# A change to a kernel

A Trainium2 kernel in raw Bass. Each change is traced through the code before it is run; then its result is given, and at the end why.

## The inputs

From the reference program:

~~~python
D_MODEL = 1024
BATCH = 1
SEQ = 512
DEPTH = 2
DEC_BATCH = 8
DEC_SEQ = 1
PAST_LEN = 1024
PAGE_SIZE = 128
N_EVEN = (DEPTH + 1) // 2
N_ODD = DEPTH // 2
D_FF = 2816
EPS = 1e-6
CONV_CH = D_MODEL // 2
CONV_W = 31
SB_HEADS = 8
SB_HEAD_DIM = (D_MODEL // 2) // SB_HEADS
SB_QBLOCK = 128
SB_BIAS_INIT = -8.0
M_D_INNER = 2 * D_MODEL
M_HEAD_DIM = 64
M_HEADS = M_D_INNER // M_HEAD_DIM
M_GROUPS = 4
M_HPG = M_HEADS // M_GROUPS
M_D_STATE = 128
M_CONV_W = 4
M_CONV_DIM = M_D_INNER + 2 * M_GROUPS * M_D_STATE
M_CHUNK = 128
M_IN = M_D_INNER + M_CONV_DIM + M_HEADS
AB_IN = 2 * CONV_CH + 3 * SB_HEADS * SB_HEAD_DIM
AB_MIX = CONV_CH + SB_HEADS * SB_HEAD_DIM
kernel_name = 'stickbreak_conformer_mamba2_hybrid_step'
F32 = jnp.float32
~~~

The reference program's inputs, by name, type and shape:

~~~text
x_prompt: float32 [1, 512, 1024]
x_sample: float32 [8, 1, 1024]
cache_sb_k: float32 [1, 80, 128, 8, 64]
cache_sb_v: float32 [1, 80, 128, 8, 64]
state_conv_a: float32 [1, 8, 30, 512]
state_mamba_conv: float32 [1, 8, 3, 3072]
state_ssm: float32 [1, 8, 32, 64, 128]
page_table: int32 [8, 8]
ffn1_norm: float32 [2, 1024]
ffn1_gate: float32 [2, 1024, 2816]
ffn1_up: float32 [2, 1024, 2816]
ffn1_down: float32 [2, 2816, 1024]
mix_norm: float32 [2, 1024]
ffn2_norm: float32 [2, 1024]
ffn2_gate: float32 [2, 1024, 2816]
ffn2_up: float32 [2, 1024, 2816]
ffn2_down: float32 [2, 2816, 1024]
final_norm: float32 [1024]
ab_in_proj: float32 [1, 1024, 2560]
conv_a_w: float32 [1, 31, 512]
conv_a_b: float32 [1, 512]
conv_a_ln_g: float32 [1, 512]
conv_a_ln_b: float32 [1, 512]
sb_beta_bias: float32 [1, 8]
ab_out_proj: float32 [1, 1024, 1024]
m_in_proj: float32 [1, 1024, 5152]
m_conv_w: float32 [1, 4, 3072]
m_conv_b: float32 [1, 3072]
m_dt_bias: float32 [1, 32]
m_A_log: float32 [1, 32]
m_D: float32 [1, 32]
m_norm: float32 [1, 2048]
m_out_proj: float32 [1, 2048, 1024]
~~~

## The kernel

This version passes the check below. Parts that the changes do not touch are left out, as marked.

~~~python
from contextlib import ExitStack
import concourse.bass as bass
from concourse import mybir
F32 = mybir.dt.float32
F32R = mybir.dt.float32r
I32 = mybir.dt.int32
ALU = mybir.AluOpType
ACT = mybir.ActivationFunctionType
AX = mybir.AxisListType
P = 128
class Chain:
    def __init__(self, eng, sem):
# ... lines 13 to 17 left out
def bass_trunk(nc, d, o):
    _, T, DM = d["x_prompt"].shape
    B = d["x_sample"].shape[0]
    NT = T + B
    H2 = NT // 2
    KB = DM // P
# ... lines 24 to 28 left out
    NTT = T // P
# ... lines 30 to 32 left out
    _, NPHYS, PAGE, NH, DH = d["cache_sb_k"].shape
    HD = NH * DH
    NPG = d["page_table"].shape[1]
    MH = d["m_A_log"].shape[1]
    MDI = d["m_norm"].shape[1]
    MP, MN = d["state_ssm"].shape[3:]
    MCW, MCD = d["m_conv_w"].shape[1:]
    MG = (MCD - MDI) // (2 * MN)
    HPG = MH // MG
    GB = MDI // MG // P
    EPS = 1e-6
    assert PAGE == P and MN == P and HD == CCH == 4 * P and GB == 4 and MP == DH == 64 and KB == 8 and H2 % 2 == 0
# ... lines 45 to 53 stand in the diff
    N_F = [2 * 0, NS_FFN + NS_A, 2 * NS_FFN + NS_A, 3 * NS_FFN + NS_A + NS_M]
    N_A = NS_FFN
    N_M = 3 * NS_FFN + NS_A
    N_END = 4 * NS_FFN + NS_A + NS_M
    FFN_W = [("ffn1", 0), ("ffn2", 0), ("ffn1", 1), ("ffn2", 1)]
    with ExitStack() as top:
        def sb_in(stack, name, shape, dt=F32):
            return stack.enter_context(nc.sbuf_tensor(name, shape, dt))
# ... lines 62 to 65 left out
        xT = sb("xT", [P, KB, NT])
        hh = sb("hh", [P, KB, NT], F32R)
        hl = sb("hl", [P, KB, NT], F32R)
        raw = sb("raw", [P, 2, 2048])
        wh = sb("wh", [P, 2, 2048], F32R)
        wl = sb("wl", [P, 2, 2048], F32R)
# ... lines 72 to 78 left out
        vec = sb("vec", [P, NV1])
        cwv = sb("cwv", [P, CW * CB])
        mwv = sb("mwv", [P, MCW * MCD // P])
        V_NORM = {("ffn1", 0): 0, ("ffn1", 1): KB, ("mix", 0): 2 * KB, ("mix", 1): 3 * KB,
                  ("ffn2", 0): 4 * KB, ("ffn2", 1): 5 * KB, ("final", 0): 6 * KB}
        V_CB, V_LG, V_LB = 7 * KB, 7 * KB + CB, 7 * KB + 2 * CB
        V_MB = 7 * KB + 3 * CB
        V_MN = V_MB + MCD // P
        PS = top.enter_context(nc.psum_tensor("PS", [P, 8, 512], F32))
# ... lines 88 to 90 left out
        w_ready = sem("w_ready")
        w_used = sem("w_used")
# ... lines 93 to 160 left out
        def split_hi(act, n, p, half, cols=2048):
            act.wait_ge(landed[p], 32 * half + 32)
            act.wait_ge(w_used, n + 1)
            act.activation(wh[:, p, 0:cols], raw[:, p, 0:cols], ACT.Copy).then_inc(w_hi, 1)
        def split_lo(dve, n, p, cols=2048):
            dve.wait_ge(w_hi, n + 1)
            dve.tensor_tensor(wl[:, p, 0:cols], raw[:, p, 0:cols], wh[:, p, 0:cols].bitcast(F32),
                              ALU.subtract).then_inc(w_ready, 1)
        def hi_static(act, n):
            if n < N_END:
                split_hi(act, n, n % 2, n // 2, slot_cols(n))
        def lo_static(dve, n):
            if n < N_END:
                split_lo(dve, n, n % 2, slot_cols(n))
        def slot_cols(n):
            return sum(a.shape[1] * a.shape[2] for a, _ in slot_parts(n))
        def mm3(pe, outs, w, k0, nk, rh, rl, m=P, before=None):
            ins = None
            for k in range(nk):
                if before:
                    before(k)
                c = w(k)
                for a, (x, y) in enumerate(((wh, rh), (wh, rl), (wl, rh))):
                    for half, out in enumerate(outs):
                        ins = pe.matmul(out, x[:, k0, c:c + m], y[:, k, half * H2:(half + 1) * H2],
                                        start=k == 0 and a == 0, stop=k == nk - 1 and a == 2)
            return ins
        def halves2(ap):
# ... lines 189 to 194 stand in the diff
        rstd = sb("rstd", [P, NT])
# ... lines 196 to 206 left out
        def norm_sum(pool, i, j):
            pool.wait_ge(norm_acc, i * (KB + 1) + 1 + j)
            pool.tensor_tensor(sqr[:, :], xT[:, j, :], xT[:, j, :], ALU.mult).then_inc(norm_sq, 1)
            pool.wait_ge(norm_sq, i * KB + 1 + j)
            pool.tensor_tensor(ssum[:, :], ssum[:, :], sqr[:, :], ALU.add).then_inc(norm_acc, 1)
        def norm_split_hi(act, col, j):
            act.activation(hh[:, j, :], xT[:, j, :], ACT.Copy, scale=vec[:, bass.ds(col + j, 1)]).then_inc(norm_hi, 1)
        def norm_split_lo(dve, i, col, j):
            dve.wait_ge(norm_hi, i * KB + 1 + j)
            dve.scalar_tensor_tensor(out=hl[:, j, :], in0=xT[:, j, :], scalar=vec[:, bass.ds(col + j, 1)],
                                     in1=hh[:, j, :].bitcast(F32), op0=ALU.mult, op1=ALU.subtract)\
                .then_inc(norm_lo, 1)
# ... lines 219 to 239 left out
        def stage_setup(st):
# ... lines 241 to 262 left out
            def _(sp):
# ... lines 264 to 268 left out
            def _(pool):
# ... lines 270 to 280 left out
            def _(pe):
# ... lines 282 to 309 left out
            def _(dve):
# ... lines 311 to 343 left out
            def _(act):
# ... lines 345 to 382 left out
        KH = KB // 2
        A11, A12, A21, A22 = (slice(i * KH * P, (i + 1) * KH * P) for i in range(4))
        S1, S2, S4 = (slice(i * KH * P, (i + 1) * KH * P) for i in range(3))
        def stage_ffn(f):
# ... lines 387 to 389 left out
            with ExitStack() as st:
# ... lines 391 to 456 left out
                def ahead(kind, part, t, u, n):
                    if isinstance(t, int):
                        return slot_cols(n + 1 + 2 * t)
                    return 2048 if kind == "f" else FPARTS[part][1] * P
# ... lines 461 to 474 left out
                def _(sp):
# ... lines 476 to 500 left out
                def _(pool):
# ... lines 502 to 507 left out
                def _(act):
                    for phase in phases:
# ... lines 510 to 565 left out
                        def token_mix(u):
# ... lines 567 to 569 left out
                            for k in ks:
                                if u == 1 and k % 2 == 1:
                                    act.wait_ge(slot_out, S0 + 3)
                                act.activation(xw[k % 2][:, 0:2, :], halves(xT[:, k, :]), ACT.Copy,
                                               scale=vec[:, fw + k:fw + k + 1])
                                act.activation(xw[k % 2][:, 2:4, :], halves(xT[:, KH + k, :]), ACT.Copy,
                                               scale=vec[:, fw + KH + k:fw + KH + k + 1]).then_inc(t_act, 1)
# ... lines 577 to 590 left out
                    if f == 3:
# ... lines 592 to 596 left out
                        for t in (2, 3):
                            act.activation(yout[:, t, 0:DM - P], yout[:, t, 0:DM - P], ACT.Copy,
                                           scale=rstd[:, t:t + 1]).then_inc(turn_act, 1)
                        act.wait_ge(turn_tr, TR + KB)
                        act.activation(yout[0:B, NTT, 0:DM - P], yout[0:B, NTT, 0:DM - P], ACT.Copy,
                                       scale=rstd[0:B, NTT:NTT + 1])
                        act.activation(yout[0:B, NTT, lastk], PS[0:B, tok_bank(KB - 1) + 1, 0:P], ACT.Copy,
                                       scale=rstd[0:B, NTT:NTT + 1]).then_inc(turn_act, 1)
# ... lines 605 to 850 left out
        def stage_a():
# ... lines 852 to 864 left out
            with ExitStack() as st:
# ... lines 866 to 927 left out
                def between(i):
                    return [i - QS] if i in (QS, QS + 1) else []
# ... lines 930 to 1219 left out
                def _(act):
# ... lines 1221 to 1326 left out
                def _(dve):
                    ch = Chain(dve, S["d_chain"])
# ... lines 1329 to 1488 left out
                    for i in range(4):
# ... lines 1490 to 1492 left out
                        for j in range(2):
                            if j == 0:
                                dve.wait_ge(S["u0_mm"], KS + i + 1)
                            else:
                                dve.wait_ge(w_used, n + 3)
                            k = 2 * i + j
                            free = S[f"u{j}_free"]
                            dve.tensor_tensor(halves(xT[:, k, :]), halves(xT[:, k, :]), PS[:, 2 * j:2 * j + 2, 0:H2],
                                              ALU.add).then_inc(free, 1)
                    for k in range(KB):
                        dve.wait_ge(S[f"u{k % 2}_free"], KS + k // 2 + 1)
                        norm_split_lo(dve, 2, V_NORM[FFN_W[1]], k)
        def stage_m():
            N0 = N_M
            MT = MCW - 1
            NBX = MCD // P
            GC = GB * P
            TAIL = MT + B
            NR = 4
            NX = GB + 2
            FAR = -1.0e30
# ... lines 1514 to 1519 stand in the diff
                cbT = sb_in(st, "cbT", [P, NTT, P])
                dec = sb_in(st, "dec", [P, 2, T])
                cdec = sb_in(st, "cdec", [P, 2, T - P])
                grs = sb_in(st, "grs", [P, NT])
# ... lines 1524 to 1529 left out
                bsr = sb_in(st, "bsr", [B, 2 * MN])
                xdt = sb_in(st, "xdt", [P, GB, B])
                ysm = sb_in(st, "ysm", [P, GB, B])
                exs = sb_in(st, "exs", [P, GB, 2 * B])
                dtT = dec[:, :, :].rearrange("p a c -> p (a c)")[0:MH, 0:NT]
                daT = cdec[:, :, :].rearrange("p a c -> p (a c)")[0:MH, 0:NT]
# ... lines 1536 to 1546 left out
                etot = sb_in(st, "etot", [P, NTT, MH])
                wend = sb_in(st, "wend", [P, NTT, MH])
                causal = btok[:, 0, :]
                hout = sqr[:, 0:GB * MN].rearrange("p (j n) -> p j n", j=GB)
# ... lines 1551 to 1561 stand in the diff
                         "xdt_done ms0 ms1 ms2 ms3 ms_new ms_prod ms_y ms_st0 ms_st1 ms_st2 ms_st3 ysq_done yms_done "
                         "ysd_done yh_done yl_done gated ho_tr ho_cp ho_st t_tr t_cp uo_mm x_final").split()
                S = SM
                S.update({n: sem("m_" + n) for n in names})
                def o_slot(g, q):
                    return M_SLOT[("out", g, q)]
                def table_units(g):
                    return [("z", g, q, j) for q in range(2 if g + 1 < MG else 1) for j in range(2)]
# ... lines 1570 to 1574 left out
                    return None if k is None else ("z", g, 1, k)
                def slot_of(unit):
# ... lines 1577 to 1583 stand in the diff
                def conv_block(g, k):
# ... lines 1585 to 1590 stand in the diff
                def _(sp):
                    sp.wait_ge(w_used, N0 + 2)
# ... lines 1593 to 1596 left out
                    sp.dma_start(o[10][0, :, 0:MT - 1, :], d["state_mamba_conv"][0][:, 1:MT, :]).then_inc(stored, 16)
# ... lines 1598 to 1611 left out
                    def ahead(n):
                        load_static(sp, N0 + n + 2)
# ... lines 1614 to 1617 left out
                    def next_state(k):
                        sp.wait_ge(S["ms_new"], k + 1)
                        if k % B == 2:
                            load_rows(k // B, 3)
                        sp.dma_start(ssm(o[11][0, k % B], k // B), ms_b[:, k % NR, :, :])\
                            .then_inc(S[f"ms_st{k % NR}"], 16)
# ... lines 1624 to 1631 stand in the diff
                        sp.dma_start(brow[g].rearrange("(b n) -> b n", b=B), bsr[:, :]).then_inc(S["bs_st"], 16)
# ... lines 1633 to 1652 stand in the diff
                            k += 1
                        sp.wait_ge(S["ho_cp"], g + 1)
                        sp.dma_start(ssm(o[6][0, 0], g), hout[:, :, :]).then_inc(S["ho_st"], 16)
# ... lines 1656 to 1658 left out
                    sp.dma_start(o[5][0, 0], ttail[0:MT, :]).then_inc(stored, 16)
                    sp.dma_start(o[10][0, :, MT - 1, :], ttail[MT:TAIL, :]).then_inc(stored, 16)
                    n_stores[0] += 2
                @block.gpsimd
                def _(pool):
                    pool.wait_ge(w_used, N0 + 2)
                    pool.memset(causal[:, :], 0.0).then_inc(S["masks"], 1)
                    pool.memset(xraw[:, :, 0:MT], 0.0).then_inc(S["masks"], 1)
# ... lines 1667 to 1683 left out
                    for k in range(MG * B):
# ... lines 1685 to 1696 left out
                        pool.tensor_tensor(s, s, t, ALU.add).then_inc(S["ms_new"], 1)
                        pool.wait_ge(S["ms_new"], k + 1)
                        pool.tensor_tensor(t, s, cc, ALU.mult).then_inc(S["ms_prod"], 1)
                    pool.wait_ge(S["ho_st"], 16 * MG)
                    norm_zero(pool, 5)
                    for j in range(KB):
                        pool.wait_ge(S["x_final"], j + 1)
                        norm_sum(pool, 5, j)
                @block.tensor
                def _(pe):
# ... lines 1707 to 1712 left out
                    def project(unit):
                        n, j = slot_of(unit), unit[3]
                        if j == 0:
                            pe.wait_ge(w_ready, N0 + n + 3)
                        if frees(n, j) >= 1:
                            pe.wait_ge(S[f"u{j}_free"], frees(n, j))
                        ins = mm3(pe, [PS[:, 2 * j + h, 0:H2] for h in range(2)], lambda k: (j * KB + k) * P,
                                  (N0 + n) % 2, KB, hh, hl)
# ... lines 1721 to 1727 stand in the diff
                    r = B * MT
# ... lines 1729 to 1747 left out
                    pe.matmul(PS[:, 5, 0:NTT * MH], ident[:, P - 1:P].to_broadcast([P, P]),
                              ttok[:, 1, :, :].rearrange("p t h -> p (t h)"), start=True, stop=True)\
                        .then_inc(S["tot"], 1)
# ... lines 1751 to 1768 stand in the diff
                            pe.wait_ge(S["dec_exp"], i - 1)
# ... lines 1770 to 1789 left out
                    for g in range(MG):
                        xc = xcs[:, g % 2, :, :]
                        units = table_units(g)
                        def between(k):
                            if k < len(units):
                                project(units[k])
# ... lines 1796 to 1802 left out
                        def sample_rows():
                            pe.wait_ge(S["silu_done"], NX * (g + 1))
                            if g >= 1:
                                pe.wait_ge(S["dec_exp"], g * HPG)
                            else:
                                pe.wait_ge(S["tot"], 2)
                            for j in range(2):
                                ins = pe.transpose(PS[0:B, 4, j * MN:(j + 1) * MN], xc[:, GB + j, T:NT], ident[:, :])
                            pe.wait_ge(S["smp_exp"], 1)
                            for j in range(GB):
                                ins = expand(PS[:, 4, 2 * MN + j * 2 * B:2 * MN + (j + 1) * 2 * B], g * HPG + 2 * j,
                                             smp[:, :])
                            ins.then_inc(S["exs_mm"], 1)
                        def chunk_state(t):
# ... lines 1817 to 1819 left out
                            pe.matmul(PS[:, 6 + t % 2, 0:GC], btok[:, t, :], dtxe[:, t % 2, :], start=True,
                                      stop=True).then_inc(S["s_mm"], 1)
# ... lines 1822 to 1832 stand in the diff
                            pe.wait_ge(S["ho_cp"], g)
# ... lines 1834 to 1839 left out
                        for t in range(NTT):
                            ins = pe.matmul(PS[:, 7, t * P:(t + 1) * P], xc[:, GB, t * P:(t + 1) * P],
                                            xc[:, GB + 1, t * P:(t + 1) * P], start=True, stop=True)
                        ins.then_inc(S["cb_mm"], 1)
# ... lines 1844 to 1864 stand in the diff
                            if hd + 2 < HPG:
# ... lines 1866 to 1905 left out
                def _(act):
                    def first(unit):
# ... lines 1908 to 1910 left out
                        if kind == "x":
                            k = 2 * q + j
                            cb = conv_block(g, k)
                            act.wait_ge(S[f"u{j}_free"], frees(slot_of(unit), j) + 1)
                            act.activation(tails[:, cb, :], xraw[:, j, T:T + TAIL], ACT.Copy)
                            act.activation(xcs[:, g % 2, k, 0:T], xraw[:, j, 0:T], ACT.Identity,
                                           scale=mwv[:, cb:cb + 1], bias=vec[:, V_MB + cb:V_MB + cb + 1])\
                                .then_inc(S["tap0"], 1)
                    def silu(unit):
# ... lines 1920 to 1922 left out
                        for k in (2 * q, 2 * q + 1):
                            if kind == "z":
                                act.wait_ge(S[f"u{k % 2}_free"], frees(slot_of(unit), k % 2) + 1)
                                act.activation(zs[:, k, :], zs[:, k, :], ACT.Silu).then_inc(S["z_done"], 1)
                            else:
                                act.wait_ge(S["conv_done"], g * NX + k + 1)
                                act.activation(xcs[:, g % 2, k, :], xcs[:, g % 2, k, :], ACT.Silu)\
                                    .then_inc(S["silu_done"], 1)
                    def both(unit):
                        first(unit)
                        silu(unit)
                    hi_static(act, N0 + 1)
# ... lines 1935 to 1941 stand in the diff
                    act.wait_ge(S["dt"], 3)
                    act.activation(dtT[:, :], dtT[:, :], ACT.Ln, bias=1.0).then_inc(S["dt"], 1)
                    act.wait_ge(S["dt"], 6)
                    act.activation(smp[:, B:2 * B], daT[:, T:NT], ACT.Exp).then_inc(S["smp_exp"], 1)
# ... lines 1946 to 1951 left out
                    act.activation(etot[:, :, :].rearrange("p t h -> p (t h)"), PS[:, 5, 0:NTT * MH], ACT.Exp,
                                   scale=-1.0).then_inc(S["tot"], 1)
# ... lines 1954 to 1958 left out
                    def group_root(g):
                        act.wait_ge(S["yms_done"], g + 1)
                        act.activation(halves(sdev[:, :]), PS[:, 6:8, 0:H2], ACT.Sqrt, bias=epst[:, 0:1])\
                            .then_inc(S["ysd_done"], 1)
                    for g in range(MG):
                        units = table_units(g)
# ... lines 1965 to 1989 stand in the diff
                            if i >= 2:
# ... lines 1991 to 2014 left out
                        if g >= 1:
                            act.wait_ge(S["ho_st"], 16 * g)
# ... lines 2017 to 2024 left out
                        act.activation(zs[:, :, T:NT], xcs[:, g % 2, 0:GB, T:NT], ACT.Square)\
                            .then_inc(S["ysq_done"], 1)
                        if last[0] == "x":
# ... lines 2028 to 2034 stand in the diff
                        else:
                            group_root(g)
                            for q in range(2):
                                hi_static(act, N0 + o_slot(g, q) + 1)
                        if g == MG - 1:
                            for k in range(KB):
                                act.wait_ge(S["x_final"], k + 1)
                                norm_split_hi(act, V_NORM[FFN_W[3]], k)
                @block.vector
                def _(dve):
                    ch = Chain(dve, S["d_chain"])
                    def evacuate(unit):
# ... lines 2047 to 2051 left out
                        else:
                            dve.wait_ge(w_used, N0 + n + 3)
                        ps = PS[:, 2 * j:2 * j + 2, 0:H2]
                        free = S[f"u{j}_free"]
# ... lines 2056 to 2062 left out
                        dve.tensor_tensor(halves(x[:, MT:MT + NT]), ps, halves(rstd[:, :]), ALU.mult).then_inc(free, 1)
                    def conv(unit):
# ... lines 2065 to 2071 left out
                        dve.wait_ge(S[f"u{j}_free"], frees(slot_of(unit), j) + 1)
# ... lines 2073 to 2077 left out
                        dve.wait_ge(S["tap0"], g * NX + k + 1)
                        for w in range(1, MCW):
                            ins = dve.scalar_tensor_tensor(out=out[:, 0:T], in0=x[:, w:w + T], scalar=tap(w),
                                                           in1=out[:, 0:T], op0=ALU.mult, op1=ALU.add)
                            if w < MCW - 1:
                                ch(ins)
                        ins.then_inc(S["conv_done"], 1)
# ... lines 2085 to 2092 stand in the diff
                        dve.tensor_copy(mst[:, i * 12:(i + 1) * 12, :],
                                        PS[:, 6 + i, 0:12 * r].rearrange("p (c r) -> p c r", c=12))\
# ... lines 2095 to 2100 left out
                    dve.scalar_tensor_tensor(out=dtT[:, :], in0=daT[:, :], scalar=0.0, in1=dtT[:, :], op0=ALU.max,
                                             op1=ALU.add).then_inc(S["dt"], 1)
# ... lines 2103 to 2138 left out
                    dve.tensor_copy(dcol[:, :], PS[:, 6, 0:MH // 2]).then_inc(S["dcol_in"], 1)
# ... lines 2140 to 2144 left out
                    dve.tensor_tensor(wend[:, :, :], ttok[:, 1, :, :],
                                      PS[:, 5, 0:NTT * MH].rearrange("p (t h) -> p t h", t=NTT),
                                      ALU.subtract).then_inc(S["tot"], 1)
# ... lines 2148 to 2157 left out
                    dve.wait_ge(S["tot"], 7)
# ... lines 2159 to 2188 stand in the diff
                        hs = slice(g * HPG, (g + 1) * HPG)
                        def between(k):
                            if k < len(units):
                                evacuate(units[k])
# ... lines 2193 to 2201 left out
                        def state(t):
                            i = g * NTT + t
                            dve.wait_ge(S["s_mm"], i + 1)
                            if t == 0:
                                dve.tensor_copy(hT[:, 0, :], PS[:, 6, 0:GC]).then_inc(S["s_done"], 1)
# ... lines 2207 to 2212 left out
                        def sample_y(b):
                            k = g * B + b
                            dve.wait_ge(S["ms_prod"], k + 1)
                            dve.tensor_reduce(ysm[:, :, b], ms_t[:, k % 2, :, :], AX.X, ALU.add)\
                                .then_inc(S["ms_y"], 1)
# ... lines 2218 to 2247 stand in the diff
                            dve.scalar_tensor_tensor(out=xc[:, pair, 0:T], in0=xc[:, pair, 0:T],
                                                     scalar=dcol[:, g * GB + pair:g * GB + pair + 1],
                                                     in1=PS[:, 7, :], op0=ALU.mult, op1=ALU.add)\
# ... lines 2251 to 2256 left out
                        def decays(hd):
# ... lines 2258 to 2260 left out
                                              cbT[:, :, :].rearrange("p t c -> p (t c)"), ALU.mult)
                            dve.wait_ge(S["exp_bc"], i + 1)
# ... lines 2263 to 2268 stand in the diff
                            if hd % 2 == 1:
                                pair_y(hd // 2)
                            if hd % 2 == 0 and hd >= 2 and (g < MG - 1 or hd <= 4):
# ... lines 2272 to 2299 left out
                            conv(last)
# ... lines 2301 to 2308 stand in the diff
                        add_out(MG - 1, q)
                    norm_split_lo(dve, 5, V_NORM[FFN_W[3]], KB - 1)
        with ExitStack() as first:
# ... lines 2312 to 2318 left out
def kernel(**inputs):
# ... lines 2320 to 2331 left out
    b, ts, _ = s["x_sample"]
    ne, _, _, nh, dh = s["cache_sb_k"]
    no, _, mh, mp, mn = s["state_ssm"]
# ... lines 2335 to 2339 left out
    outs = [nc.dram_tensor(f"out_{i}_dram", sh, _mybir.dt.float32, kind="ExternalOutput").ap()
# ... lines 2341 to 2344 left out
~~~

## The check

Each version is built for the chip and then run in the instruction-level simulator with its race detector on. The run must end, and the outputs must be finite and agree with the reference within bounds. A version can fail by a data race, a semaphore race, a deadlock, NaN or inf, wrong values, a read of memory that it has not written, or a refusal by the build. The simulator fills memory that was never written with NaN and refuses most reads of bytes that still belong to an earlier tile. The race detector takes semaphore waits and drains, with what follows from them, as order. Queue order serves between TensorE's matmuls and transposes, except in the row-tile case below; on another engine it does not order a compute instruction's write after an earlier compute instruction's read, whatever the distance. It also counts as data races, when nothing orders them, two engines on one PSUM bank and 32-partition quadrant, reads included; two matmuls from different row tiles of one tiling mode into one bank and quadrant; and two Pool instructions in which different Q7 cores both read or both write the same 16 partitions, the cores being counted from each operand's start partition. A wait on an engine's compute instruction covers its earlier compute instructions. Most reads of SBUF or PSUM bytes last written under another tensor's name are refused, padding included.

## Change 1, to the kernel above

~~~diff
--- before.py
+++ after.py
@@ -45,9 +45,10 @@
     NS_FFN = NF + len(FPARTS) * KB
     NS_A = 10 + 4
     M_ORDER = [("dt", 0, 0)] + [("x", 0, q) for q in range(3)]
-    for g in range(MG):
-        M_ORDER += [("z", g, 0)] + [("out", g - 1, q) for q in range(2) if g >= 1] + [("z", g, 1)]
-        M_ORDER += [("x", g + 1, q) for q in range(3) if g + 1 < MG]
+    M_ORDER += [("z", 0, q) for q in range(2)]
+    for g in range(1, MG):
+        M_ORDER += [("x", g, q) for q in range(3)] + [("z", g, 0), ("out", g - 1, 0)]
+        M_ORDER += [("z", g, 1), ("out", g - 1, 1)] if g < MG - 1 else [("out", g - 1, 1), ("z", g, 1)]
     M_ORDER += [("out", MG - 1, q) for q in range(2)]
     M_SLOT = {unit: n for n, unit in enumerate(M_ORDER)}
     NS_M = len(M_ORDER)
@@ -189,6 +190,9 @@
             return ap.rearrange("p u (h c) -> p (u h) c", h=2)
         def halves(ap):
             return ap.rearrange("p (h c) -> p h c", h=2)
+        with ExitStack() as rounded:
+            ssumR = sb_in(rounded, "ssumR", [P, NT], F32R)
+            sqrR = sb_in(rounded, "sqrR", [P, NT], F32R)
         ssum = sb("ssum", [P, NT])
         sqr = sb("sqr", [P, NT])
         sdev = sb("sdev", [P, NT])
@@ -1514,6 +1518,8 @@
             with ExitStack() as st:
                 zs = sb_in(st, "zs", [P, GB, NT])
                 xraw = sb_in(st, "xraw", [P, 2, MT + NT])
+                with ExitStack() as rounded:
+                    xcsR = sb_in(rounded, "xcsR", [P, 2, NX, NT], F32R)
                 xcs = sb_in(st, "xcs", [P, 2, NX, NT])
                 dtxe = sb_in(st, "dtxe", [P, 2, GC])
                 btok = sb_in(st, "btok", [P, NTT, MN])
@@ -1551,11 +1557,10 @@
                 flat = xcs[:, 1, :, :].rearrange("p a c -> p (a c)")
                 strows = flat[0:B * MT, 0:MCD]
                 ttail = xcs[:, 0, :, :].rearrange("p a c -> p (a c)")[0:TAIL, 0:MCD]
-                with ExitStack() as scan:
-                    dtx = sb_in(scan, "dtx", [P, NTT, GC])
-                    hT = sb_in(scan, "hT", [P, NTT, GC])
-                yh = sb_in(st, "yh", [P, GB, NT], F32R)
-                yl = sb_in(st, "yl", [P, GB, NT], F32R)
+                with ExitStack() as rounded:
+                    dtxR = sb_in(rounded, "dtxR", [P, 2, NT], F32R)
+                dtx = sb_in(st, "dtx", [P, NTT, GC])
+                hT = sb_in(st, "hT", [P, NTT, GC])
                 names = ("st_in masks st_step u0_mm u0_free u1_free d_chain g_chain dt exa acs_done smp_exp tot dcol_in "
                          "tap0 conv_done silu_done z_done xt_tr dtx_done bt_tr bt_cp cb_mm cb_done s_mm s_done "
                          "head_bc rows_hl win_in dec_exp exp_bc cdec_c y_mm y_done exs_mm exs_cp bs_st bcs_in0 bcs_in1 bcs_in2 "
@@ -1577,7 +1582,7 @@
                     kind, g, q, _ = unit
                     return M_SLOT[(kind, g, q)]
                 def frees(n, j, turn=0):
-                    return (1 - j if n >= 1 else 0) + max(n - 1, 0) + turn \
+                    return (j if n >= 1 else 0) + max(n - 1, 0) + turn \
                         + sum(1 for g in range(MG) for q in range(2) if o_slot(g, q) < n)
                 def u0s(n):
                     return sum(1 for kind, _, _ in M_ORDER[:n] if kind in ("x", "z"))
@@ -1585,6 +1590,12 @@
                     return g * GB + k if k < GB else MDI // P + g + (k - GB) * MG
                 def ssm(ap, g):
                     return ap[g * HPG:(g + 1) * HPG].rearrange("h q n -> (h q) n").rearrange("(j p) n -> p j n", p=P)
+                def y_high(g, k):
+                    if k < 2:
+                        return xcsR[:, g % 2, GB + k, :]
+                    return (ssumR, sqrR)[k - 2][:, :] if g < MG - 1 else dtxR[:, k - 2, :]
+                def y_low(g, k):
+                    return xcsR[:, g % 2, k, :]
                 byh = lambda a: a.rearrange("p (h q) -> p h q", h=HPG)
                 perh = lambda a: a.rearrange("p (h a) -> p h a", a=1).to_broadcast([P, HPG, MP])
                 @block.sync
@@ -1624,8 +1635,12 @@
                         if k + NR - 1 < MG * B:
                             load_state(k + NR - 1)
                     for g in range(MG):
-                        units = [unit for unit in table_units(g) if unit[3] == 0]
-                        ahead(slot_of(units[0]))
+                        k = g * B
+                        def states(upto):
+                            for i in range(k, g * B + upto):
+                                next_state(i)
+                            return g * B + upto
+                        ahead(M_SLOT[("z", g, 0)])
                         if g >= 1:
                             ahead(o_slot(g - 1, 0))
                         sp.wait_ge(S["exs_cp"], g + 1)
@@ -1633,20 +1648,15 @@
                         sp.wait_ge(S["bs_st"], 16 * (g + 1))
                         for j in range(3):
                             load_rows(g, j)
-                        k = g * B
+                        if g < MG - 1:
+                            ahead(M_SLOT[("z", g, 1)])
                         if g >= 1:
+                            k = states(3)
                             ahead(o_slot(g - 1, 1))
-                            for _ in range(3):
-                                next_state(k)
-                                k += 1
-                        for unit in units[1:]:
-                            ahead(slot_of(unit))
                         for hd in range(HPG):
                             unit = head_unit(g, hd)
                             if unit and unit[3] == 0:
-                                while k < g * B + (min(5 + hd // 2, B) if g >= 1 else hd):
-                                    next_state(k)
-                                    k += 1
+                                k = states(min(6 + hd // 2, B) if g >= 1 else hd)
                                 ahead(slot_of(unit))
                         while k < (g + 1) * B:
                             next_state(k)
@@ -1721,7 +1731,7 @@
                         ins.then_inc(S["u0_mm"] if j == 0 else w_used, 1)
                     pe.wait_ge(w_ready, N0 + 3)
                     pe.wait_ge(slot_out, 3 * NS_FFN + 1)
-                    mm3(pe, [PS[0:MH, h, 0:H2] for h in range(2)], lambda k: k * MH, N0 % 2, KB, hh, hl, m=MH,
+                    mm3(pe, [PS[0:MH, 2 + h, 0:H2] for h in range(2)], lambda k: k * MH, N0 % 2, KB, hh, hl, m=MH,
                         before=wait_h(pe, 4)).then_inc(w_used, 1)
                     norm_mean(pe, 4, 4)
                     pe.wait_ge(S["st_in"], 64)
@@ -1751,18 +1761,27 @@
                     project(("x", 0, 1, 1))
                     project(("x", 0, 2, 0))
                     project(("x", 0, 2, 1))
-                    def project_out(g, q):
+                    def out_piece(g, q, j):
                         def yl_in(k):
                             pe.wait_ge(S["yl_done"], g * GB + k + 1)
                         n = o_slot(g, q)
-                        pe.wait_ge(w_ready, N0 + n + 3)
+                        if j == 0:
+                            pe.wait_ge(w_ready, N0 + n + 3)
+                        pe.wait_ge(S[f"u{j % 2}_free"], frees(n, j % 2, j // 2))
+                        b = 2 * (j % 2)
+                        p = (N0 + n) % 2
+                        for k in range(GB):
+                            if q == 0 and j == 0:
+                                yl_in(k)
+                            c = slice((k * 4 + j) * P, (k * 4 + j + 1) * P)
+                            for i, (w, y) in enumerate(((wh, y_high), (wh, y_low), (wl, y_high))):
+                                for h in range(2):
+                                    ins = pe.matmul(PS[:, b + h, 0:H2], w[:, p, c], y(g, k)[:, h * H2:(h + 1) * H2],
+                                                    start=k == 0 and i == 0, stop=k == GB - 1 and i == 2)
+                        ins.then_inc(S["uo_mm"] if j < 3 else w_used, 1)
+                    def project_out(g, q):
                         for j in range(4):
-                            pe.wait_ge(S[f"u{j % 2}_free"], frees(n, j % 2, j // 2))
-                            b = 2 * (j % 2)
-                            ins = mm3(pe, [PS[:, b + h, 0:H2] for h in range(2)],
-                                      lambda k: (k * 4 + j) * P, (N0 + n) % 2, GB, yh, yl,
-                                      before=yl_in if q == 0 and j == 0 else None)
-                            ins.then_inc(S["uo_mm"] if j < 3 else w_used, 1)
+                            out_piece(g, q, j)
                     def head_bc(g, hd):
                         i = g * HPG + hd
                         if hd >= 2:
@@ -1822,11 +1841,19 @@
                         between(0)
                         if g >= 1:
                             group_mean(g - 1)
-                        sample_rows()
+                            sample_rows()
                         between(1)
                         if g >= 1:
-                            for q in range(2):
-                                project_out(g - 1, q)
+                            project_out(g - 1, 0)
+                            between(2)
+                            between(3)
+                        else:
+                            sample_rows()
+                        def cover(j):
+                            if g >= 1:
+                                out_piece(g - 1, 1, j)
+                            elif j < 2:
+                                between(2 + j)
                         pe.wait_ge(S["silu_done"], NX * (g + 1))
                         if g >= 1:
                             pe.wait_ge(S["ysd_done"], g)
@@ -1844,21 +1871,23 @@
                         pe.wait_ge(S["exs_cp"], g + 1)
                         x_tokens(0)
                         x_tokens(1)
-                        between(2)
+                        cover(0)
                         pe.wait_ge(S["bt_cp"], g + 1)
                         chunk_state(0)
                         pe.wait_ge(S["cb_done"], g + 1)
                         chunk_state(1)
                         x_tokens(2)
                         x_tokens(3)
-                        between(3)
+                        cover(1)
                         pe.wait_ge(S["dtx_done"], (g + 1) * NTT)
                         head_bc(g, 0)
                         head_bc(g, 1)
                         chunk_state(2)
                         chunk_state(3)
+                        cover(2)
                         pe.wait_ge(S["s_done"], (g + 1) * NTT - 1)
                         exp_bc(g, 0)
+                        cover(3)
                         pe.wait_ge(S["s_done"], (g + 1) * NTT)
                         for hd in range(HPG):
                             i = g * HPG + hd
@@ -1935,7 +1964,7 @@
                     norm_root(act, 4, 4)
                     act.wait_ge(S["st_in"], 64)
                     act.activation(hvec[:, 3:4], hvec[:, 1:2], ACT.Exp).then_inc(S["exa"], 1)
-                    act.wait_ge(S["u0_free"], 1)
+                    act.wait_ge(S["u1_free"], 1)
                     act.activation(daT[:, :], daT[:, :], ACT.Identity, bias=hvec[:, 0:1]).then_inc(S["dt"], 1)
                     act.wait_ge(S["dt"], 2)
                     act.activation(dtT[:, :], dtT[:, :], ACT.Exp).then_inc(S["dt"], 1)
@@ -1965,25 +1994,34 @@
                         both(units[0])
                         if g >= 1:
                             group_root(g - 1)
-                        act.wait_ge(S["exs_mm"], g + 1)
+                        def sample_copy():
+                            act.wait_ge(S["exs_mm"], g + 1)
+                            if g >= 1:
+                                act.wait_ge(S["bs_st"], 16 * g)
+                                act.wait_ge(S["ms_new"], g * B)
+                            act.activation(exs[:, :, :], PS[:, 4, 2 * MN:2 * MN + GB * 2 * B]
+                                           .rearrange("p (j c) -> p j c", j=GB), ACT.Copy)
+                            act.activation(bsr[:, :], PS[0:B, 4, 0:2 * MN], ACT.Copy).then_inc(S["exs_cp"], 1)
                         if g >= 1:
-                            act.wait_ge(S["bs_st"], 16 * g)
-                            act.wait_ge(S["ms_new"], g * B)
-                        act.activation(exs[:, :, :], PS[:, 4, 2 * MN:2 * MN + GB * 2 * B]
-                                       .rearrange("p (j c) -> p j c", j=GB), ACT.Copy)
-                        act.activation(bsr[:, :], PS[0:B, 4, 0:2 * MN], ACT.Copy).then_inc(S["exs_cp"], 1)
+                            sample_copy()
                         both(units[1])
                         if g >= 1:
-                            for q in range(2):
-                                hi_static(act, N0 + o_slot(g - 1, q) + 1)
+                            hi_static(act, N0 + o_slot(g - 1, 0) + 1)
+                            for unit in units[2:]:
+                                both(unit)
+                        else:
+                            sample_copy()
                         act.wait_ge(S["bt_tr"], g + 1)
                         act.activation(btok[:, :, :], PS[:, 6, :].rearrange("p (t n) -> p t n", t=NTT), ACT.Copy)\
                             .then_inc(S["bt_cp"], 1)
                         act.wait_ge(S["cb_mm"], g + 1)
                         act.activation(cbT[:, :, :], PS[:, 7, :].rearrange("p (t c) -> p t c", t=NTT), ACT.Copy)\
                             .then_inc(S["cb_done"], 1)
-                        for unit in units[2:]:
-                            both(unit)
+                        if g >= 1:
+                            hi_static(act, N0 + o_slot(g - 1, 1) + 1)
+                        else:
+                            for unit in units[2:]:
+                                both(unit)
                         def decays(hd):
                             i = g * HPG + hd
                             act.wait_ge(S["head_bc"], i + 1)
@@ -2028,7 +2066,9 @@
                             first(last)
                         for k in range(GB):
                             c = V_MN + g * GB + k
-                            act.activation(yh[:, k, :], xcs[:, g % 2, k, :], ACT.Copy, scale=vec[:, c:c + 1])\
+                            if k == 3 and g < MG - 1:
+                                act.wait_ge(S["ho_st"], 16 * (g + 1))
+                            act.activation(y_high(g, k), xcs[:, g % 2, k, :], ACT.Copy, scale=vec[:, c:c + 1])\
                                 .then_inc(S["yh_done"], 1)
                         if last[0] == "x":
                             silu(last)
@@ -2085,8 +2125,8 @@
                     lo_static(dve, N0 + 1)
                     norm_rstd(dve, 4)
                     dve.wait_ge(w_used, N0 + 3)
-                    dve.tensor_tensor(halves(daT[:, :]), PS[0:MH, 0:2, 0:H2], halves(rstd[0:MH, :]), ALU.mult)\
-                        .then_inc(S["u0_free"], 1)
+                    dve.tensor_tensor(halves(daT[:, :]), PS[0:MH, 2:4, 0:H2], halves(rstd[0:MH, :]), ALU.mult)\
+                        .then_inc(S["u1_free"], 1)
                     r = B * MT
                     for i in range(2):
                         dve.wait_ge(S["st_step"], 1)
@@ -2159,30 +2199,31 @@
                     def group_rstd(g):
                         dve.wait_ge(S["ysd_done"], g + 1)
                         ch(dve.reciprocal(grs[:, :], sdev[:, :]))
-                    def add_out(g, q, then={}):
+                    def add_piece(g, q, j):
                         n = o_slot(g, q)
-                        lo_static(dve, N0 + n + 1)
+                        if j == 0:
+                            lo_static(dve, N0 + n + 1)
+                        if j < 3:
+                            dve.wait_ge(S["uo_mm"], 6 * g + 3 * q + j + 1)
+                        else:
+                            dve.wait_ge(w_used, N0 + n + 3)
+                        k = 4 * q + j
+                        b = 2 * (j % 2)
+                        free, cnt = S[f"u{j % 2}_free"], frees(n, j % 2, j // 2) + 1
+                        tmp = xraw[:, j % 2, MT:MT + NT]
+                        dve.tensor_tensor(halves(tmp), PS[:, b:b + 2, 0:H2], halves(grs[:, :]), ALU.mult)\
+                            .then_inc(free, 1)
+                        dve.wait_ge(free, cnt)
+                        ins = dve.tensor_tensor(xT[:, k, :], xT[:, k, :], tmp, ALU.add)
+                        if g < MG - 1:
+                            ch(ins)
+                            return
+                        ins.then_inc(S["x_final"], 1)
+                        if k >= 1:
+                            norm_split_lo(dve, 5, V_NORM[FFN_W[3]], k - 1)
+                    def add_out(g, q):
                         for j in range(4):
-                            if j < 3:
-                                dve.wait_ge(S["uo_mm"], 6 * g + 3 * q + j + 1)
-                            else:
-                                dve.wait_ge(w_used, N0 + n + 3)
-                            k = 4 * q + j
-                            b = 2 * (j % 2)
-                            free, cnt = S[f"u{j % 2}_free"], frees(n, j % 2, j // 2) + 1
-                            tmp = xraw[:, j % 2, MT:MT + NT]
-                            dve.tensor_tensor(halves(tmp), PS[:, b:b + 2, 0:H2], halves(grs[:, :]), ALU.mult)\
-                                .then_inc(free, 1)
-                            dve.wait_ge(free, cnt)
-                            ins = dve.tensor_tensor(xT[:, k, :], xT[:, k, :], tmp, ALU.add)
-                            if g < MG - 1:
-                                ch(ins)
-                                if j in then:
-                                    then[j]()
-                                continue
-                            ins.then_inc(S["x_final"], 1)
-                            if k >= 1:
-                                norm_split_lo(dve, 5, V_NORM[FFN_W[3]], k - 1)
+                            add_piece(g, q, j)
                     for g in range(MG):
                         xc = xcs[:, g % 2, :, :]
                         units = table_units(g)
@@ -2218,30 +2259,48 @@
                         between(0)
                         if g >= 1:
                             group_rstd(g - 1)
-                        dve.wait_ge(S["exs_cp"], g + 1)
-                        dve.tensor_tensor(xdt[:, :, :], xc[:, 0:GB, T:NT], exs[:, :, 0:B], ALU.mult)\
-                            .then_inc(S["xdt_done"], 1)
+                        def sample_dt():
+                            dve.wait_ge(S["exs_cp"], g + 1)
+                            dve.tensor_tensor(xdt[:, :, :], xc[:, 0:GB, T:NT], exs[:, :, 0:B], ALU.mult)\
+                                .then_inc(S["xdt_done"], 1)
+                        def cover(j):
+                            if g >= 1:
+                                add_piece(g - 1, 1, j)
+                                if g < MG - 1:
+                                    sample_y(4 + j)
+                                else:
+                                    sample_y(2 + j)
+                            elif j < 2:
+                                between(2 + j)
+                        if g >= 1:
+                            sample_dt()
                         between(1)
                         if g >= 1:
-                            add_out(g - 1, 0, {3: lambda: sample_y(0)})
-                            add_out(g - 1, 1, {0: lambda: sample_y(1), 2: lambda: sample_y(2),
-                                               3: lambda: sample_y(3)})
+                            for j in range(4):
+                                add_piece(g - 1, 0, j)
+                                if j % 2 == 1:
+                                    sample_y(j // 2)
+                            if g < MG - 1:
+                                between(2)
+                                sample_y(2)
+                                between(3)
+                                sample_y(3)
+                        else:
+                            sample_dt()
                         dt_x(0)
                         dt_x(1)
-                        between(2)
+                        cover(0)
                         state(0)
                         dt_x(2)
                         state(1)
                         dt_x(3)
-                        between(3)
+                        cover(1)
                         state(2)
                         state(3)
-                        early = 1
-                        if g >= 1:
-                            sample_y(4)
-                            early = 5
-                        else:
+                        cover(2)
+                        if g == 0:
                             sample_y(0)
+                        early = 1 if g == 0 else B if g < MG - 1 else 6
                         dve.wait_ge(S["cb_done"], g + 1)
                         def pair_y(pair):
                             dve.wait_ge(S["y_mm"], g * HPG + 2 * pair + 2)
@@ -2263,6 +2322,7 @@
                             dve.tensor_tensor(cdec[:, i % 2, :], xc[:, GB + 1, P:T], PS[:, 6, 0:T - P],
                                               ALU.mult).then_inc(S["cdec_c"], 1)
                         decays(0)
+                        cover(3)
                         for hd in range(HPG):
                             if hd + 1 < HPG:
                                 decays(hd + 1)
@@ -2301,8 +2361,8 @@
                         for k in range(GB):
                             dve.wait_ge(S["yh_done"], g * GB + k + 1)
                             c = V_MN + g * GB + k
-                            dve.scalar_tensor_tensor(out=yl[:, k, :], in0=xc[:, k, :], scalar=vec[:, c:c + 1],
-                                                     in1=yh[:, k, :].bitcast(F32), op0=ALU.mult, op1=ALU.subtract)\
+                            dve.scalar_tensor_tensor(out=y_low(g, k), in0=xc[:, k, :], scalar=vec[:, c:c + 1],
+                                                     in1=y_high(g, k).bitcast(F32), op0=ALU.mult, op1=ALU.subtract)\
                                 .then_inc(S["yl_done"], 1)
                     group_rstd(MG - 1)
                     for q in range(2):
~~~

### Trace

1. Hunks in order.
 - M_ORDER: new slot order.
 - ssumR and sqrR: F32R names over ssum and sqr.
 - xcsR: the same over xcs.
 - yh and yl removed; dtxR laid over dtx; dtx and hT now belong to `st`.
 - `frees`: `(1 - j)` becomes `j`.
 - y_high and y_low: new places for the split y.
 - SP: `ahead` and `states` reordered.
 - PE: dt moves to banks 2-3; `out_piece`; sample_rows, between and cover reordered.
 - ACT: waits u1_free; sample_copy and hi_static moved; an ho_st wait before k == 3.
 - DVE: dt evacuation from banks 2-3 increments u1_free; `add_piece`; cover; `early`; y_low.

2. Slot order. M_ORDER is dt, x0 ×3, z00, z01, then x1 ×3, z10, out00, z11, out01, and so on; for g=3 it is x3 ×3, z30, out20, out21, z31, out30, out31. The length is 1+12+8+8 = 29, as before. PE at g=0 issues between(0), between(1), then cover(0) and cover(1) as between(2) and between(3), which is z00 then z01. At g=1 it issues z10, project_out(0,0), between(2), between(3), four out_piece(0,1,j), then the x2 units in the heads. At g=3 table_units has two entries, so between(2) does nothing, and z31 comes in the heads after out21. Every trip matches the list.

3. Do the weight splits keep that order? ACT at g=1: `both` of z10 leads to out00, `hi_static(act, N0 + o_slot(g - 1, 0) + 1)` splits z11, `both` of z11 leads to out01, and the last call splits x2's first slot. DVE pairs these with `lo_static` in `evacuate` and in `add_piece`, each at j == 0. SP loads slot n+2: z10 loads z11, out00 loads out01, z11 loads x(2,0), out01 loads x(2,1). At g=3, z30 loads out21, out20 loads z31, out21 loads out30, and z31 in the heads loads out31. No slot is skipped or loaded twice.

4. Counts after moving dt. At n=1, frees(1,0)=0 and frees(1,1)=1: the one free from dt is now on u1. Each x or z slot adds one to both j; each out slot adds two (one from n-1, one from the sum). out_piece j=2 waits frees(n,0,1), one more than j=0, met by piece 0's evacuation. The ACT wait for daT moved to u1_free 1 together with its increment, and only DVE increments it.

5. Banks for dt and x00. `project(("x",0,0,0))` has no free wait for banks 0-1 now. The dt matmul before it uses `before=wait_h(pe, 4)` for all eight k, which follows the previous stage's xT evacuations. For banks 2-3 at dt's start, the wait is `slot_out` at 3*NS_FFN+1. The FFN lines that map that count to banks are left out, so this access is only partly shown.

6. Space and placement. yh plus yl took 2·4·520·4 = 16640 bytes over dtx plus hT (16384). Now dtx and hT stand alone, 256 bytes fewer. ssumR/sqrR and xcsR have the shapes of the tensors that follow them, and dtxR (4160 bytes) lies inside dtx (8192), so no new bytes are needed.

7. Are the y locations free when written? For k<2, the target is xcsR[:, g%2, 4+k], the B and C blocks. Their readers are PE products and DVE `cdec`, all before the y sums that ACT has already squared. k=2 goes to ssum, read before that for norm 4. k=3 goes to sqr, where hout lives; `act.wait_ge(S["ho_st"], 16 * (g + 1))` precedes it. At g=3, k=2,3 go to dtx, whose last PE reads precede y_mm. y_low overwrites exactly the element range its own in0 reads, after `yh_done` k+1, which covers ACT's read and its earlier ones.

8. Are they kept until PE has read them? xcs[:, g%2] is rewritten by x(g+2), whose matmuls PE issues in group g+1 after out_piece(g,1,3). The Trainium skill states that matmuls complete in program order; tap0 waits for u_free, which waits for those matmuls. hout of g+1 follows PE's later ho transposes. Pool's norm_zero waits ho_st 64, which follows group 3's transposes and therefore out21. The ttail copy lines are left out; its source transposes have to follow the x3 tails, and their PE position is not shown.

9. Tensor names. PE reads y through the R names that wrote it, all 520 columns. Afterwards xcs is rewritten by tap0 (0:T) and conv, hout is rewritten in full before its store, and norm_zero and norm_sum rewrite ssum and sqr. F32R outputs come from ACT Copy and DVE, as the removed yh and yl did; the bitcast to F32 keeps the shape.

10. Does the new ho_st wait close a cycle? SP stores hout after next_state up to (g+1)·B and ho_cp. Those need Pool and sample_y on DVE, which stand before the DVE loop that waits yh_done. conv(last) needs tap0, which `first(last)` issues before the y loop. No cycle.

11. State ring. Pool's item k needs ms_y of k-2. SP's states(3) reaches ms_new of item 2, needing sample_y(0), which follows out piece 1 of q=0. State 3 is loaded by next_state(0), so sample_y(3) before dt_x(0) can run. cover(0) and cover(1) use states 4 and 5, loaded by next_state(1) and (2). cover(2) and cover(3) use 6 and 7, loaded by next_state(3) and (4), which SP issues at its first head unit, `states(min(6 + hd//2, B))`. The largest such call, item 7, needs sample_y(5): cover(1), or cover(3) at g=3. Nothing there waits for a head.

12. cover(0) on DVE waits for w_hi of the slot after out(g-1,1); ACT splits it after cb_mm, which PE issues before x_tokens(0). DVE cover(3) follows decays(0), whose exp_bc PE issues before its own cover(3). Both orders advance. The lines that consume `early` are left out; B, B and 6 equal the samples already done.

13. Weighing. The riskiest new access is y held in xcs, ssum and sqr while PE still reads it; PE order plus the u_free chain closes it, and the ho_st wait closes sqr. The weaker points are banks 2-3 at dt's start and the ttail position, neither shown failing. The forecast is a pass.

Verdict before the run: it passes the check (chance of passing: 73 in 100).

### Result

The version passed the check. It also gave the right result on a Trainium2 chip.

## Why change 1 passed

A near version read memory that it had not written, or went out of bounds:

~~~text
RuntimeError: Attempt to read data for sbuf tensor yh (id: 111) accessed memory that's potentially conflicting with
  - dtx (line 62, 
~~~

From that version to this one (the hunks that bear on the fault; 3 others are left out):

~~~diff
--- before.py
+++ after.py
@@ -1516,4 +1519,6 @@
                 zs = sb_in(st, "zs", [P, GB, NT])
                 xraw = sb_in(st, "xraw", [P, 2, MT + NT])
+                with ExitStack() as rounded:
+                    xcsR = sb_in(rounded, "xcsR", [P, 2, NX, NT], F32R)
                 xcs = sb_in(st, "xcs", [P, 2, NX, NT])
                 dtxe = sb_in(st, "dtxe", [P, 2, GC])
@@ -1553,9 +1558,8 @@
                 strows = flat[0:B * MT, 0:MCD]
                 ttail = xcs[:, 0, :, :].rearrange("p a c -> p (a c)")[0:TAIL, 0:MCD]
-                with ExitStack() as scan:
-                    dtx = sb_in(scan, "dtx", [P, NTT, GC])
-                    hT = sb_in(scan, "hT", [P, NTT, GC])
-                yh = sb_in(st, "yh", [P, GB, NT], F32R)
-                yl = sb_in(st, "yl", [P, GB, NT], F32R)
+                with ExitStack() as rounded:
+                    dtxR = sb_in(rounded, "dtxR", [P, 2, NT], F32R)
+                dtx = sb_in(st, "dtx", [P, NTT, GC])
+                hT = sb_in(st, "hT", [P, NTT, GC])
                 names = ("st_in masks st_step u0_mm u0_free u1_free d_chain g_chain dt exa acs_done smp_exp tot dcol_in "
                          "tap0 conv_done silu_done z_done xt_tr dtx_done bt_tr bt_cp cb_mm cb_done s_mm s_done "
@@ -1587,4 +1591,10 @@
                 def ssm(ap, g):
                     return ap[g * HPG:(g + 1) * HPG].rearrange("h q n -> (h q) n").rearrange("(j p) n -> p j n", p=P)
+                def y_high(g, k):
+                    if k < 2:
+                        return xcsR[:, g % 2, GB + k, :]
+                    return (ssumR, sqrR)[k - 2][:, :] if g < MG - 1 else dtxR[:, k - 2, :]
+                def y_low(g, k):
+                    return xcsR[:, g % 2, k, :]
                 byh = lambda a: a.rearrange("p (h q) -> p h q", h=HPG)
                 perh = lambda a: a.rearrange("p (h a) -> p h a", a=1).to_broadcast([P, HPG, MP])
@@ -2051,5 +2067,7 @@
                         for k in range(GB):
                             c = V_MN + g * GB + k
-                            act.activation(yh[:, k, :], xcs[:, g % 2, k, :], ACT.Copy, scale=vec[:, c:c + 1])\
+                            if k == 3 and g < MG - 1:
+                                act.wait_ge(S["ho_st"], 16 * (g + 1))
+                            act.activation(y_high(g, k), xcs[:, g % 2, k, :], ACT.Copy, scale=vec[:, c:c + 1])\
                                 .then_inc(S["yh_done"], 1)
                         if last[0] == "x":
~~~

The change delays the q = 1 out pieces of group g-1. PE now issues `out_piece(g - 1, 1, j)` through `cover(j)`, the first after `x_tokens(0)` and `x_tokens(1)`. DVE issues `dt_x(0)` and `dt_x(1)` before `cover(0)`. The split y must therefore outlive the next group's first `dtx` writes.

Before, `dtx` and `hT` sat in an ExitStack closed ahead of `yh` and `yl`, so both pairs shared bytes. That was safe because `project_out` ran for both q before `x_tokens(0)`. The near version moved the pieces but kept that layout. Its message names a read of `yh` conflicting with `dtx`, likely PE's read in a delayed piece after `dt_x`. `state(0)` writing `hT` over `yl` would be a like fault (not run).

What keeps it right is `y_high` and `y_low`. For g < 3, y lies in `xcsR`, `ssumR` and `sqrR`. `dtxR` serves only at g = 3, when no later group writes `dtx`. `act.wait_ge(S["ho_st"], 16 * (g + 1))` guards `sqr`, whose bytes hold `hout`, until the store has read them. xcs half g % 2 is next filled by x(g+2), which PE projects after the last delayed piece.

The refusal of bytes last written under another tensor's name is the check's stated rule.

The trace in hindsight. The forecast was right. Steps 7 and 8 decided it: they follow y in its new homes until PE's last read, though they never say that the delayed pieces are why `dtx` could no longer be shared below g = 3.

Step 11 is false for g = 3: "cover(2) and cover(3) use 6 and 7". There the code calls `sample_y(2 + j)`, so the four covers use samples 2 to 5; 4 to 7 holds only for g = 1 and 2. No deadlock follows.

Steps 5, 7, 8 and 12 rested partly on left-out lines: banks 2-3 at dt's start, the last readers of `ssum` and `dtx`, the `ttail` copy, and the use of `early`. The pass settles these for the checker; the correct chip run supports them.

To carry over. When matmuls are delayed past the next group's work, check every buffer they read against tensors sharing its bytes, and trace its new home to the last delayed read.
